# A change to a kernel

A Trainium2 kernel in raw Bass. Each change is traced through the code before it is run; then its result is given, and at the end why.

## The inputs

From the reference program:

~~~python
D_MODEL = 1024
BATCH = 1
SEQ = 256
DEPTH = 2
GRID_W = 64
CTX_LEN = 256
HEAD_DIM = 64
ATTN_SCALE = HEAD_DIM ** -0.5
CONV_A_CH = D_MODEL // 2
CONV_A_WIDTH = 31
CONV_B_CH = D_MODEL // 2
CONV_B_WIDTH = 3
CONV_SPLITS = [CONV_A_CH, 2 * CONV_A_CH, 2 * CONV_A_CH + CONV_B_CH, 2 * CONV_A_CH + 2 * CONV_B_CH]
CONV_IN_COLS = 2 * CONV_A_CH + 3 * CONV_B_CH
CONV_OUT_ROWS = CONV_A_CH + CONV_B_CH
GQA_Q_HEADS = (D_MODEL // 2) // HEAD_DIM
GQA_KV_HEADS = GQA_Q_HEADS // 4
NA_HEADS = (D_MODEL // 2) // HEAD_DIM
NA_WIN_ROWS = 8
NA_WIN_COLS = 16
Q_BLOCK = 128
ROPE_THETA = 10000.0
ROPE_AXIS_DIM = HEAD_DIM // 2
Q_COLS_C = GQA_Q_HEADS * HEAD_DIM
KV_COLS_C = GQA_KV_HEADS * HEAD_DIM
COLS_D = NA_HEADS * HEAD_DIM
ATTN_SPLITS = [Q_COLS_C, Q_COLS_C + KV_COLS_C, Q_COLS_C + 2 * KV_COLS_C,
               Q_COLS_C + 2 * KV_COLS_C + COLS_D, Q_COLS_C + 2 * KV_COLS_C + 2 * COLS_D]
ATTN_IN_COLS = Q_COLS_C + 2 * KV_COLS_C + 3 * COLS_D
N_GROUPS = 4
DEPTH_2 = 1
def setup_inputs(seed=0):
    out = dict(first_inputs(seed))
    for name, value in second_inputs(seed + 1).items():
        if name != "x":
            out[name + "_2"] = value
    return out
def setup_inputs(seed=0):
    import zlib
    import numpy as np
    out = dict(_drawn_inputs(seed))
    spreads = {}
    factors = {'ctx': 5.836,
     'ada_b': 4.859,
     'conv_a_dw_b': 8.0,
     'conv_a_ln_g': 8.0,
     'conv_a_ln_b': 8.0,
     'q_norm_g': 8.0,
     'k_norm_g': 8.0,
     'na_rel_bias': 8.0,
     'router_b1': 8.0,
     'router_b2': 8.0,
     'b_mod_2': 5.639,
     'norm1_g_2': 6.861,
     'ssm_a_re_2': 64.0,
     'ssm_a_im_2': 64.0,
     'ssm_log_dt_2': 64.0,
     'ssm_b_re_2': 64.0,
     'ssm_b_im_2': 64.0,
     'ssm_c_re_2': 64.0,
     'ssm_c_im_2': 64.0,
     'b_ssm_glu_2': 47.168,
     'kv_norm_g_2': 8.0,
     'idx_k_norm_g_2': 8.0,
     'norm2_g_2': 3.901}
    for name, (base, spread) in spreads.items():
        noise = np.random.default_rng([zlib.crc32(name.encode()), seed]).standard_normal(out[name].shape)
        drawn = base * np.exp(spread * noise) if base else spread * noise
        out[name] = jnp.asarray(drawn.astype(out[name].dtype))
    for name, factor in factors.items():
        out[name] = (out[name] * factor).astype(out[name].dtype)
    return out
~~~

## The kernel

This version passes the check below. Parts that the changes do not touch are left out, as marked.

~~~python
from contextlib import ExitStack
import numpy as np
import concourse.bass as bass
from concourse import mybir
ALU = mybir.AluOpType
ACT = mybir.ActivationFunctionType
F32 = mybir.dt.float32
F32R = mybir.dt.float32r
I32 = mybir.dt.int32
AX = mybir.AxisListType.X
P = 128
D = 1024
KD = D // P
SEQ = 256
TOK = 2 * SEQ
HD = 64
HEADS = 8
NE = 32
NG = 4
HID = 512
CAP = 32
# ... lines 22 to 25 left out
FFN = 2816
KF = FFN // P
# ... lines 28 to 34 left out
TAPS = 31
# ... lines 36 to 44 left out
ROUND = 12582912.0
# ... lines 46 to 62 left out
        self.sem, self.n = sem, 0
# ... lines 64 to 74 left out
    before = pieces[:EARLY]
# ... lines 76 to 81 left out
    after = cols(w["w_in_2"][0], [0, 512, 1024, 1476, 1988, 2500, 3012, 3524])
# ... lines 83 to 88 left out
    after = [None] * 2 + after[:4] + [None] * 2 + after[4:]
    return before, middle, after
def two_blocks(nc, w, out):
    before, middle, after = weight_chunks(w)
# ... lines 93 to 96 left out
    with ExitStack() as ctx:
        def sb(name, width, dt=F32):
            where[name] = -(-nc.sbuf_base // 32) * 32 + sum(widths.values()) * 4
            widths[name] = -(-width // 8) * 8
            return nc.alloc_sbuf_tensor_at(name, [P, width], dt, offset=where[name])
# ... lines 102 to 105 left out
        def sem(name):
            if name not in sems:
                sems[name] = ctx.enter_context(nc.semaphore(name))
            return sems[name]
# ... lines 110 to 112 left out
        b12 = sb("b12", 8192)
        b3 = sb("b3", B3)
        par = sb("par", PARAM_W)
        con = sb("con", CONST_W)
        ones_d = sb("ones_d", 32)
        ones_c = sb("ones_c", P)
        ones_m = sb("ones_m", 32)
        pick = sb("pick", P)
# ... lines 121 to 126 stand in the diff
        def v3(t, off, a, b):
            return t[:, off:off + a * b].rearrange("p (a b) -> p a b", a=a)
        def v4(t, off, a, b, c):
            return t[:, off:off + a * b * c].rearrange("p (a b c) -> p a b c", a=a, b=b)
        def pr(name, i=0, n=None):
            a, width = PARAM_AT[name]
            return par[:, a + i:a + (width if n is None else i + n)]
        def cn(name, i=0, n=None):
            a, width = CONST_AT[name]
            return con[:, a + i:a + (width if n is None else i + n)]
        X = v3(x_t, 0, KD, TOK)
        H = v3(h_t, 0, KD, TOK)
        ident = cn("ident")
        cond_s = v3(sm, 0, 8, 2)
        cond2_s = sm[:, 16:24]
        MOD = [v3(mods, 0, 48, 2), v3(mods, 96, 48, 2), v3(mods, 192, 48, 1)]
        def mod(i, part, k, src):
            return MOD[i][:, part * 8 + k, src:src + 1]
        def chunk(n, k, cols):
            return v3(ring, (n % RING) * SLOT, k, cols)
        v_full, v_free, a_full, a_free = sem("v_full"), sem("v_free"), sem("a_full"), sem("a_free")
        slot_loaded = [sem(f"slot_loaded{i}") for i in range(RING)]
        marks = {}
# ... lines 150 to 172 left out
        squares, cln_sq = v3(b12, 4096, KD, TOK), v3(b3, 0, 4, TOK)
        mean4, std4, inv4 = [b3[:, 4352 + P * i:4352 + P * (i + 1)] for i in range(3)]
        eps = {"ln": sm[:, 24:25], "cln": sm[:, 24:25], "rms": sm[:, 25:26]}
# ... lines 176 to 183 left out
        slot_a, slot_b = [b3[:, 3456 + 80 * i:3536 + 80 * i] for i in range(2)]
        h_q = b3[:, 3616:4640]
        diag = [b12[:, 6656:7168], b12[:, 7168:7680], b3[:, 3616:4128], b3[:, 4128:4640]]
        route, logit_t = v3(b3, 4640, 4, 36), b3[:, 4784:5040]
        sel, one1, one2, tmp32, ml = [v3(b3, 4784 + 128 * i, 4, NE) for i in range(5)]
# ... lines 189 to 194 stand in the diff
        prob = [[b3[:, 1024 + 1024 * j + 512 * i:1536 + 1024 * j + 512 * i] for i in range(2)] for j in range(3)]
        prob_t = [v3(b3, 4096 + 512 * i, 4, P) for i in range(2)]
        bias = ([h_t[:, 2048 + 384 * h:2432 + 384 * h] for h in range(5)] + [b12[:, 384 * h:384 * h + 384] for h in range(2)]
                + [b3[:, 5120:5504]])
        ident8 = b3[:, 5504:5632]
# ... lines 200 to 202 left out
        st = sm[:, 64:392]
        X2 = X[:, :, 0:SEQ]
        U = v3(h_t, 0, KD, SEQ)
# ... lines 206 to 222 left out
        p2_t = [v3(b3, 2048 + 256 * i, 2, P) for i in range(2)]
        q_lat = [b3[:, 2560 + 256 * i:2816 + 256 * i] for i in range(2)]
        lat_o = [b3[:, 3072 + 256 * i:3328 + 256 * i] for i in range(2)]
        atto = v3(h_t, 2048, 4, SEQ)
        relu4 = [v3(b3, 1536 + 1024 * t, 4, SEQ) for t in range(2)]
        reach = [P, SEQ]
        f_hid = v3(b12, 0, KF, SEQ)
        f_sil = v3(b3, 0, 4, SEQ)
        fin = v3(b12, 0, 2, D)
        block = ctx.enter_context(nc.Block())
        @block.tensor
        def _(pe):
            lane = {"v": 0, "a": 0}
            def group(which, emit, b=None):
                n = lane[which]
                full, free, banks = (v_full, v_free, V_BANKS) if which == "v" else (a_full, a_free, A_BANKS)
                if n >= 4:
                    pe.wait_ge(free, n - 3)
                emit(banks[n % 4]).then_inc(full, 1)
                lane[which] = n + 1
            def taken():
                pe.wait_ge(v_free, lane["v"])
                if lane["a"]:
                    pe.wait_ge(a_free, lane["a"])
# ... lines 247 to 254 left out
            def sum_k(o, lhs, rhs, nk, parts=()):
                for k in range(nk):
                    for event in parts:
                        pe.wait_ge(sem(event), k + 1)
                    last = pe.matmul(o, lhs(k), rhs(k), start=(k == 0), stop=(k == nk - 1))
# ... lines 260 to 275 left out
            def four_sums(b, ones, part, k, nk):
                w = part.shape[-1] // 4
                for j in range(4):
                    last = pe.matmul(b[32 * j:32 * j + 32, 0:w], ones, part[:, w * j:w * j + w],
                                     start=(k == 0), stop=(k == nk - 1), tile_position=(0, 32 * j))
                return last
            def spread_four(banks, src, w, full):
                for j in range(4):
                    pe.matmul(banks[j][:, 0:w], pick[32 * j:32 * j + 32, :], src[32 * j:32 * j + 32, 0:w],
                              start=True, stop=True, tile_position=(32 * j, 0)).then_inc(full, 1)
# ... lines 286 to 310 left out
            def transposes(b, pieces):
                for o, i in pieces:
                    last = pe.transpose(b[0:i.shape[-1], o:o + i.shape[0]], i, ident[0:i.shape[0], 0:i.shape[0]])
                return last
            def turn_state_weights(j):
                group("a", lambda b: transposes(b, [(P * i, s5w(4 * j + i)) for i in range(4)]))
            def moe(layer, tiles, pieces=((), (), ())):
# ... lines 318 to 349 left out
                def ranks(b):
                    for t in range(tiles + 1):
                        for s in range(min(t + 1, tiles)):
# ... lines 353 to 358 stand in the diff
                    for j in range(2, 4):
# ... lines 360 to 365 stand in the diff
                        turn_piece(p - 1)
                if pieces[2]:
# ... lines 368 to 373 left out
                def dispatch(b, part, buf):
                    for kk in range(2):
                        for t in range(tiles):
                            last = pe.matmul(b[:, kk * P:(kk + 1) * P], part(t, kk),
                                             b3[:, bass.ds(disp_at + t * P + buf, P)],
                                             start=(t == 0), stop=(t == tiles - 1))
                    last.then_inc(s["xq_full"], 1)
# ... lines 381 to 728 left out
            norm_sum("rms2", "squared", ones_d[:, :], [squares[:, k, 0:SEQ] for k in range(KD)])
            spread_inverse("rms2", SEQ)
            mark("ffn")
            for j in range(6):
                cols = min(512, FFN - 512 * j)
# ... lines 734 to 761 stand in the diff
            taken = Count(v_free)
            def done():
                if step.n:
                    dv.wait_ge(step.sem, step.n)
                if taken.n:
                    dv.wait_ge(v_free, taken.n)
            def full():
                dv.wait_ge(v_full, taken.n + 1)
                return V_BANKS[taken.n % 4]
            def do(ins):
                step(ins)
                done()
            def tt(o, a, b, op):
                return dv.tensor_tensor(o, a, b, op)
# ... lines 776 to 793 left out
            def banks_of(first, ntok):
                return v3(banks, 512 * first, 4, 512)[:, :, 0:ntok // 4]
            def four_full(ntok):
                dv.wait_ge(v_full, taken.n + 4)
                return banks_of(0, ntok)
# ... lines 799 to 815 left out
            def moe(layer, tiles):
# ... lines 817 to 825 left out
                step(dv.tensor_scalar(chunk_base, cn("iota", 0, 36), 64.0, None, ALU.mult))
# ... lines 827 to 859 left out
                tt(g[4], g[3], g[2], ALU.subtract).then_inc(sem(f"router_shift{layer}"), 1)
# ... lines 861 to 864 left out
                do(dv.tensor_scalar(g[6], g[5], 1.0, None, ALU.add))
                do(tt(g[6], g[6], g[1], ALU.mult))
# ... lines 867 to 884 stand in the diff
                step(dv.tensor_reduce(fl(g[0]), tm, AX, ALU.add))
                step(dv.tensor_reduce(fl(g[1]), m, AX, ALU.add))
                done()
                dv.sem_inc(sem(f"placed{layer}"), 1)
# ... lines 889 to 904 left out
                    dv.tensor_scalar(o, cn("iota", 0, width), slot_a[:, bass.ds(n, 1)], None, ALU.is_equal) \
                        .then_inc(s["disp_ready"], 1)
                    dv.wait_ge(s["disp_ready"], n * 2 + 1)
                    dv.scalar_tensor_tensor(o, cn("iota", 0, width), slot_b[:, bass.ds(n, 1)], o, ALU.is_equal, ALU.add) \
# ... lines 909 to 942 left out
            dv.memset(eps["rms"], RMS_EPS).then_inc(sem("ones"), 1)
# ... lines 944 to 959 left out
            dv.wait_ge(a_free, marks["mods"][1])
            add_bias(0, "ada_b0", 0, 2)
            scales(0, 1)
# ... lines 963 to 968 stand in the diff
            done()
            for m in range(4):
                dv.wait_ge(a_free, marks[f"conv1_{m}"][1])
# ... lines 972 to 975 left out
            for tap in range(TAPS):
                for m in range(4):
                    o = a_val[:, m, :].rearrange("p (s n) -> p s n", s=2)
                    src = ya_pad[:, m, :, tap:tap + SEQ]
                    wt = pr("dwa", m * TAPS + tap, 1)
# ... lines 981 to 1172 left out
            dv.wait_ge(a_free, marks["router_pieces1"][1])
            add_bias(2, "b_mod", 0, 3)
            scales(2, 1)
# ... lines 1176 to 1204 stand in the diff
            rms("rms1", "norm1", 1, sem("x_normed3"))
            for m in range(4):
                b = full()
# ... lines 1208 to 1363 left out
            def add_y(name, source, first):
                ready = Count(sem(f"{name}_ready"))
                for k in range(KD):
                    dv.wait_ge(source, first + k + 1)
                    ready(tt(X2[:, k, :], X2[:, k, :], U[:, k, :], ALU.add))
            add_y("rms2", a_free, marks["y_block2"][1] - 8)
            rms("rms2", "norm2", 4, sem("rms2_ready"))
            for m in range(KF):
# ... lines 1372 to 1382 stand in the diff
            def full():
                ac.wait_ge(a_full, taken.n + 1)
                return A_BANKS[taken.n % 4]
            def act(o, i, f, **kw):
                return ac.activation(o, i, f, **kw)
            def modulate(i, part, event, source=None):
                for k in range(KD):
                    if source:
                        ac.wait_ge(sem(source), k + 1)
                    ins = act(H[:, k, SEQ:TOK], X[:, k, SEQ:TOK], ACT.Identity, scale=mod(i, part + 1, k, 1),
                              bias=mod(i, part, k, 1))
                    ins.then_inc(sem(event), 1)
            def square(name, z, nk, sq, source):
                for k in range(nk):
                    if source == f"{name}_centred" and k == nk - 1:
                        ac.wait_ge(v_free, marks[f"{name}_mean"][0])
                    else:
                        ac.wait_ge(sem(source), k + 1)
                    act(sq[:, k, 0:z.shape[-1]], z[:, k, :], ACT.Square).then_inc(sem(f"{name}_squared"), 1)
            def take_mean(ntok):
                b = full()
                taken(act(mean4[:, 0:ntok // 4], b[:, 0:ntok // 4], ACT.Copy))
            def root(name, ntok):
                b = full()
                taken(act(std4[:, 0:ntok // 4], b[:, 0:ntok // 4], ACT.Sqrt, bias=eps[name[:-1]]))
            def scaled(name, k, nk):
                if k < nk - 1:
                    ac.wait_ge(sem(f"{name}_scaled"), k + 2)
                else:
                    ac.wait_ge(v_free, marks[f"{name}_inverse"][0])
            def gain(i, j, ntok, g_name, b_name, between=None):
# ... lines 1414 to 1418 left out
                for k in range(KD):
                    scaled(f"ln{i}", k, KD)
                    act(X[:, k, 0:ntok], X[:, k, 0:ntok], ACT.Identity, scale=pr(g_name, 8 * j + k, 1),
                        bias=pr(b_name, 8 * j + k, 1)).then_inc(sem(f"x_normed{i}"), 1)
# ... lines 1423 to 1426 left out
            def gated(i, part, ntok, o):
                for m in range(KD):
                    b = full()
                    for src in range(ntok // SEQ):
                        ins = act(o[:, m, src * SEQ:(src + 1) * SEQ], b[:, src * SEQ:(src + 1) * SEQ], ACT.Copy,
                                  scale=mod(i, part, m, src))
                    taken(ins)
            def moe(layer, tiles, pieces=((), (), ())):
# ... lines 1435 to 1467 left out
                def take_quarter(n, b, at):
                    ac.wait_ge(s["xq_full"], n + 1)
                    act(xe_wide[:, bass.ds(at, 256)], b[:, 0:256], ACT.Copy).then_inc(s["xq_taken"], 1)
                wide = xe_wide.rearrange("p (b k s) -> p b k s", b=2, k=KD)
                def take_xe(n, buf, c):
                    ac.wait_ge(s["xq_taken"], n + 4)
                    src = wide[:, bass.ds(buf, 1), :, bass.ds(c * CAP, CAP)].rearrange("p b k s -> p (b k) s")
                    act(xe, src, ACT.Copy).then_inc(s["xe_taken"], 1)
                def take_h(q):
                    src = h_tok[:, 0:tiles, :].rearrange("p t (d k) -> p t k d", k=KD)[:, :, bass.ds(q * 2, 2), :]
                    act(v4(h_q, 0, 4, 2, P)[:, 0:tiles], src, ACT.Copy) \
                        .then_inc(s["hq_ready"], 1)
                for q in range(4):
                    take_quarter(q, bank[q], 256 * q)
                take_xe(0, 0, 0)
                for i in range(4):
                    b = full()
# ... lines 1485 to 1491 stand in the diff
                    act(silu_g, bank[0][:, 0:P], ACT.Silu).then_inc(s["gate_taken"], 1)
                    take_quarter(n + 4, bank[3], ((n + 4) % 8) * 256)
                    ac.wait_ge(s["hidt_full"], n + 1)
                    act(hid_t, bank[0][:, 0:P], ACT.Copy).then_inc(s["hidt_taken"], 1)
                    take_xe(n + 1, (n + 1) % 8 // 4, (n + 1) % 4)
                    take_h((n + 1) % 4)
                    ac.wait_ge(s["y_full"], n + 1)
                    act(y_sb, bank[2][:, 0:256], ACT.Copy).then_inc(s["y_taken"], 1)
                ac.wait_ge(sem(f"moe_done{layer}"), 1)
                for k in range(KD):
                    for src in range(ntok // SEQ):
                        ins = act(H[:, k, src * SEQ:(src + 1) * SEQ], acc[:, k, src * SEQ:(src + 1) * SEQ], ACT.Copy,
                                  scale=mod(layer, 5, k, src))
                    ins.then_inc(sem(f"y_moe{layer}"), 1)
# ... lines 1506 to 1509 left out
            act(sm[:, 0:16], pr("cond"), ACT.Silu).then_inc(sem("cond_ready"), 1)
            act(cond2_s, pr("cond2"), ACT.Silu).then_inc(sem("cond_ready"), 1)
            ac.wait_ge(sem("dve_step"), 2)
            ac.wait_ge(sem("cond_ready"), 2)
            act(cond_pad[:, :, 0:2], cond_s, ACT.Copy).then_inc(sem("cond_padded"), 1)
            act(cond_pad[:, :, 2:3], cond2_s.unsqueeze(2), ACT.Copy).then_inc(sem("cond_padded"), 1)
# ... lines 1516 to 1534 left out
            ac.wait_ge(v_free, 4)
            ac.wait_ge(a_free, taken.n)
            modulate(0, 0, "h_a0")
            p = EARLY
            for j, (dst, f) in enumerate(((None, None), (a_sig, ACT.Sigmoid), (c_gate, ACT.Copy), (None, None),
                                          (b_gate, ACT.Copy))):
                for m in range(4):
                    if dst is not None:
                        b = full()
                        taken(act(dst[:, m, :], b[:, :], f))
                    if m % 2 and j < 4:
                        piece_step(p)
                        p += 1
            take_turned(11)
            take_mean(TOK)
            square("cln", a_val, 4, cln_sq, "cln_centred")
            root("cln_", TOK)
            for m in range(4):
                scaled("cln", m, 4)
                act(a_val[:, m, :], a_val[:, m, :], ACT.Silu, scale=pr("cln_g", m, 1), bias=pr("cln_b", m, 1)) \
                    .then_inc(sem("conv_ya"), 1)
            ac.wait_ge(sem("mods_ready"), 2)
            gated(0, 2, TOK, H)
            gain(0, 0, TOK, "ln1_g", "ln1_b")
            modulate(0, 3, "h2_a0", "x_normed0")
            moe(0, 4, ROUTER0)
            take_piece(18)
            take_piece(19)
            gain(1, 0, TOK, "ln2_g", "ln2_b", lambda: take_piece(20))
# ... lines 1564 to 1566 left out
            act(dt, pr("log_dt"), ACT.Exp).then_inc(sem("dt_ready"), 1)
# ... lines 1568 to 1571 left out
            act(sinv, turn, ACT.Sin, scale=TWO_PI).then_inc(sem("angle_done"), 1)
            act(cosv, cosv, ACT.Sin, scale=TWO_PI).then_inc(sem("angle_done"), 1)
# ... lines 1574 to 1584 left out
            def exponentials(u):
                for i in range(2):
# ... lines 1587 to 1593 left out
                    act(prob[u % 3][i], bank[2 * (u % 2) + i][:, :], ACT.Exp, scale=SCALE, bias=st[:, 72 + at:73 + at],
                        accum_out=st[:, 80 + at:81 + at]).then_inc(sem("exp_done"), 1)
            exponentials(0)
            for u in range(17):
# ... lines 1598 to 1600 left out
                    continue
                for i in range(2):
                    ac.wait_ge(sem("pt_full"), 2 * u - 1 + i)
                    if u >= 2:
                        ac.wait_ge(sem("o_full"), u - 1)
                    act(prob_t[i].rearrange("p k n -> p (k n)"), bank[4 + i][:, :], ACT.Copy).then_inc(sem("pt_taken"), 1)
            gated(1, 2, SEQ, y_gated)
            gain(2, 1, SEQ, "ln1_g", "ln1_b")
            moe(1, 2, ROUTER1)
            gain(3, 1, SEQ, "ln2_g", "ln2_b")
            ac.wait_ge(sem("x_normed3"), KD)
            square("rms1", X2, KD, squares, "x_normed3")
# ... lines 1613 to 1685 left out
            for u in range(16):
# ... lines 1687 to 1693 left out
                taken(act(p2_t[t].rearrange("p k n -> p (k n)")[:, 0:reach[t]], b[:, 0:reach[t]], ACT.Copy))
                if u % 2 and u < 13:
                    piece_step(LATENT[u // 2])
            take_values(7)
            take_turned(LATENT[-1])
            ac.wait_ge(sem("merged"), 1)
            gated(2, 2, SEQ, U)
            square("rms2", X2, KD, squares, "rms2_ready")
            root("rms2", SEQ)
            shift("rms2", 3, "u2_ready")
            for m in range(KF):
                b = full()
# ... lines 1706 to 1720 stand in the diff
            def do(ins):
                step(ins)
                po.wait_ge(step.sem, step.n)
            for layer, tiles in ((0, 4), (1, 2)):
                ntok = tiles * P
                s = {k: sem(f"{k}{layer}") for k in ("comb_ready", "part_full")}
                po.wait_ge(sem(f"h_copied{layer}"), 2 * tiles)
                for k in range(KD):
                    po.memset(acc[:, k, 0:ntok], 0.0).then_inc(sem("sums_cleared"), 1)
                po.memset(comb_t[:, 0:ntok], 0.0).then_inc(s["comb_ready"], 1)
                do(po.tensor_copy(slot_id, lane))
                po.wait_ge(sem(f"placed{layer}"), 1)
                g = [small[:, 4 * i:4 * i + tiles] for i in (0, 1, 6, 5)]
                for i in range(4):
                    po.tensor_tensor(v3(diag[i], 0, tiles, P), ident.unsqueeze(1).broadcast_to([P, tiles, P]),
# ... lines 1736 to 1742 stand in the diff
                    po.tensor_scalar(weighed[:, :, 0:ntok], spread[:, 0:2, 0:ntok], slot_id, None, ALU.is_equal) \
                        .then_inc(weigh_step, 1)
                    po.wait_ge(weigh_step, n * 3 + 1)
                    po.tensor_tensor(weighed[:, :, 0:ntok], weighed[:, :, 0:ntok], spread[:, 2:4, 0:ntok], ALU.mult) \
                        .then_inc(weigh_step, 1)
                    po.tensor_scalar(slot_id, slot_id, float(CAP), None, ALU.add).then_inc(weigh_step, 1)
                    po.wait_ge(weigh_step, n * 3 + 3)
                    po.wait_ge(s["part_full"], n * KD + KD)
                    po.tensor_tensor(comb_t[:, 0:ntok], weighed[:, 0, 0:ntok], weighed[:, 1, 0:ntok], ALU.add) \
                        .then_inc(s["comb_ready"], 1)
                    po.wait_ge(s["comb_ready"], n + 2)
                if layer == 0:
                    po.wait_ge(sem("rope_done"), 1)
                    po.tensor_scalar(ident8, ident, 1.0 / SCALE, None, ALU.mult).then_inc(sem("bias_ready"), 1)
                    for h in range(HEADS):
                        po.wait_ge(sem("bias_in"), 16 * 2 * HEADS)
                        z = bias[h].rearrange("p (r c) -> p r c", r=6)
                        ins = po.tensor_tensor(z, z, cn("window").unsqueeze(1).broadcast_to([P, 6, 64]), ALU.add)
# ... lines 1761 to 1780 left out
        def _(sp):
# ... lines 1782 to 1797 left out
            def load_bias():
                sp.wait_ge(v_full, marks["heads_turned"][0])
                sp.wait_ge(a_full, marks["heads_turned"][1])
                for h in range(HEADS):
                    for rr in range(2):
                        src = w["row_bias"][h, :, 1 - rr:7 - rr, :].rearrange("q r c -> q (r c)")
                        sp.dma_start(bias[h][64 * rr:64 * rr + 64, :], src).then_inc(sem("bias_in"), 16)
            def experts(layer):
                n0 = start[f"moe{layer}"]
                ws = [w["expert_w_gate"][layer].rearrange("e (p k) n -> e p k n", p=P),
                      w["expert_w_up"][layer].rearrange("e (p k) n -> e p k n", p=P),
                      w["expert_w_down"][layer].rearrange("e (k p) n -> e p k n", p=P)]
                for j in range(6):
                    v, a = read_by[n0 + j - RING]
                    sp.wait_ge(v_full, v)
# ... lines 1813 to 1827 stand in the diff
            def after_experts(layer, name, chunks):
                total, finished = experts(layer)
                for j in range(RING):
                    if chunks[j] is None:
                        continue
                    sp.wait_ge(finished[j % 3], total[j // 3])
                    load(start[name] + j, chunks[j])
                straight_from(name, chunks, RING)
            def straight_from(name, chunks, first):
                for j in range(first, len(chunks)):
# ... lines 1838 to 1842 left out
                    if chunks[j - RING] is None:
                        sp.wait_ge(sem("scan_done"), 8)
                    else:
                        v, a = read_by[n - RING]
                        sp.wait_ge(v_full, v)
                        if a:
                            sp.wait_ge(a_full, a)
                    load(n, chunks[j])
            straight("before", before)
# ... lines 1852 to 1861 stand in the diff
def packed_params(a):
    def cols(v):
# ... lines 1864 to 1902 left out
        ident=np.eye(P), before=p[:, None] < p[None, :], iota=np.broadcast_to(n, (P, SEQ)), cos=tab(np.cos), sin=tab(np.sin),
        window=np.where((kc >= first) & (kc < first + 16), 0.0, NEG),
        causal=(n[None, None, :] <= (p[:, None, None] + P * np.arange(2)[None, :, None])).reshape(P, 512),
        rev=np.broadcast_to(NE - np.arange(NE), (P, NE)), rev4=np.broadcast_to(NG - np.arange(NG), (P, NG)),
# ... lines 1907 to 1923 left out
~~~

## The check

Each version is built for the chip and then run in the instruction-level simulator with its race detector on. The run must end, and the outputs must be finite and agree with the reference within bounds. A version can fail by a data race, a semaphore race, a deadlock, NaN or inf, wrong values, a read of memory that it has not written, or a refusal by the build. The simulator fills memory that was never written with NaN and refuses most reads of bytes that still belong to an earlier tile. The race detector takes semaphore waits and drains, with what follows from them, as order. Queue order serves between TensorE's matmuls and transposes, except in the row-tile case below; on another engine it does not order a compute instruction's write after an earlier compute instruction's read, whatever the distance. It also counts as data races, when nothing orders them, two engines on one PSUM bank and 32-partition quadrant, reads included; two matmuls from different row tiles of one tiling mode into one bank and quadrant; and two Pool instructions in which different Q7 cores both read or both write the same 16 partitions, the cores being counted from each operand's start partition. A wait on an engine's compute instruction covers its earlier compute instructions. Most reads of SBUF or PSUM bytes last written under another tensor's name are refused, padding included.

## Change 1, to the kernel above

~~~diff
--- before.py
+++ after.py
@@ -121,6 +121,7 @@
         mods = sb("mods", 96 + 96 + 48)
         sm = sb("sm", 392)
         cum = sb("cum", NE + 1 + 7, I32)
+        expert_at = sb("expert_at", NE, I32)
         banks = ctx.enter_context(nc.psum_tensor("bank", [P, 8 * 512], F32))
         bank = [banks[:, 512 * i:512 * i + 512] for i in range(8)]
         V_BANKS, A_BANKS = bank[:4], bank[4:]
@@ -189,6 +190,10 @@
         slot_e, nch = v3(b3, 5424, 4, NE), [b3[:, 5552 + 32 * i:5584 + 32 * i] for i in range(3)]
         small, chunk_base = b3[:, 5648:5776], b3[:, 5776:5812]
         slot_id, lane = b3[:, 5812:5813], sm[:, 26:27]
+        n_chunks, key, later = [b3[:, 3616 + 40 * i:3649 + 40 * i] for i in range(3)]
+        ahead, here, product, base_diag = [b3[:, 3744 + 32 * i:3776 + 32 * i] for i in range(4)]
+        order = sm[:, 30:63]
+        expert_rank, place, place_end, base = [b3[:, 3872 + i:3873 + i] for i in range(4)]
         q_tok, kv_tok, kd_t = v3(b12, 0, 2, 512), v3(b12, 1024, 4, 256), v3(b12, 2048, 4, TOK)
         vd_tok, qd_t, qc_t = v3(b12, 4096, 4, 512), v3(b12, 6144, 4, SEQ), v3(b12, 7168, 4, SEQ)
         kc_t = v3(b3, 0, 2, TOK)
@@ -353,6 +358,10 @@
                             tri = cn("before") if s == t else ones_c[:, :]
                             last = pe.matmul(b[:, NE * t:NE * t + NE], tri, sel[:, s, :],
                                              start=(s == 0), stop=(s == min(t, tiles - 1)))
+                    if layer == 0:
+                        for s in range(tiles):
+                            last = pe.matmul(b[0:NE, NE * tiles + NE:NE * tiles + NE + 1], sel[:, s, :], ones_c[:, 0:1],
+                                             start=(s == 0), stop=(s == tiles - 1))
                     return last
                 group("v", ranks)
                 if layer == 1:
@@ -360,6 +369,16 @@
                         turn_state_weights(j)
                 for p in pieces[1]:
                     turn_piece(p)
+                if layer == 0:
+                    pe.wait_ge(sem("later_ready"), 1)
+                    group("v", lambda b: pe.matmul(b[:, 0:NE + 1], n_chunks[0:NE, NE:NE + 1].broadcast_to([NE, P]),
+                                                   later[0:NE, :], start=True, stop=True))
+                    pe.wait_ge(sem("base_ready"), 1)
+                    def bases(b):
+                        pe.matmul(b[:, 0:NE], ones_c[0:NE, :], base_diag[0:NE, :], start=True, stop=True)
+                        return pe.matmul(b[:, 64:64 + NE], sm[0:NE, 26:27].broadcast_to([NE, P]), here[0:NE, :],
+                                         start=True, stop=True)
+                    group("v", bases)
                 for i, p in enumerate(pieces[2]):
                     piece(p)
                     if i:
@@ -734,28 +753,42 @@
                 channel_out(n + 12 + 2 * j, "a", lambda k: U[:, k, :], KD, cols, SEQ, () if j else ["u2_ready"])
                 channel_out(n + 13 + 2 * j, "v", lambda k: U[:, k, :], KD, cols, SEQ)
             taken()
-            for c in range(6):
+            def down_chunk(c):
                 loaded(n + 24 + c)
-                ks = range(4 * c, min(4 * c + 4, KF))
-                wt = chunk(n + 24 + c, len(ks), D)
-                for kk, k in enumerate(ks):
+                return chunk(n + 24 + c, min(4, KF - 4 * c), D)
+            def down(m, k, wt):
+                return pe.matmul(bank[m][:, 0:SEQ], wt[:, k % 4, m * P:(m + 1) * P], f_hid[:, k, :],
+                                 start=(k == 0), stop=(k == KF - 1))
+            def turn_rows(k):
+                pe.wait_ge(sem("x_gained"), k + 1)
+                for t in range(2):
+                    last = pe.transpose(bank[1 + 2 * (k // 4) + t][:, P * (k % 4):P * (k % 4) + P],
+                                        U[:, k, t * P:(t + 1) * P], ident)
+                    if k % 4 == 3:
+                        last.then_inc(sem("final_full"), 1)
+            def mean_square(k):
+                pe.wait_ge(sem("rms3_squared"), k + 1)
+                for t in range(2):
+                    last = pe.matmul(bank[0][:, t:t + 1], squares[:, k, t * P:(t + 1) * P], ones_d[:, 0:1],
+                                     start=(k == 0 and t == 0), stop=(k == KD - 1))
+                return last
+            for c in range(4):
+                wt = down_chunk(c)
+                for k in range(4 * c, 4 * c + 4):
                     for m in range(KD):
-                        last = pe.matmul(bank[m][:, 0:SEQ], wt[:, kk, m * P:(m + 1) * P], f_hid[:, k, :],
-                                         start=(k == 0), stop=(k == KF - 1))
-                        if k == KF - 1:
-                            last.then_inc(sem("down_full"), 1)
-            for k in range(KD):
-                pe.wait_ge(sem("rms3_squared"), k + 1)
-                last = four_sums(bank[0], ones_d[:, :], squares[:, k, 0:SEQ], k, KD)
+                        down(m, k, wt)
+            ends = [down_chunk(c) for c in range(4, 6)]
+            for m in range(KD):
+                for k in range(16, KF):
+                    last = down(m, k, ends[k // 4 - 4])
+                last.then_inc(sem("down_full"), 1)
+                if m >= 3:
+                    turn_rows(m - 3)
+                    mean_square(m - 3)
+            for k in range(5, KD):
+                turn_rows(k)
+                last = mean_square(k)
             last.then_inc(sem("rms3_full"), 1)
-            pe.wait_ge(sem("rms3_inverse"), 1)
-            spread_four(A_BANKS, inv4, SEQ // 4, sem("rms3_full"))
-            for t in range(2):
-                for half in range(2):
-                    pe.wait_ge(sem("final_ready"), 4 * half + 4)
-                    b = bank[1 + 2 * t + half]
-                    transposes(b, [(P * kk, X2[:, 4 * half + kk, t * P:(t + 1) * P]) for kk in range(4)]) \
-                        .then_inc(sem("final_full"), 1)
         @block.vector
         def _(dv):
             step = Count(sem("dve_step"))
@@ -867,18 +900,48 @@
                 do(dv.reciprocal(fl(g[6]), fl(g[6])))
                 do(tt(g[5], g[5], g[6], ALU.mult))
                 b = full()
-                counts = b[:, NE * tiles:NE * (tiles + 1)]
-                do(dv.tensor_scalar(nch[0], counts, 1.0 / CAP, 0.5 - 0.5 / CAP, ALU.mult, ALU.add))
-                do(dv.tensor_scalar(nch[0], nch[0], ROUND, ROUND, ALU.add, ALU.subtract))
-                do(dv.tensor_scalar(nch[0], nch[0], 1.0, None, ALU.max))
-                do(dv.tensor_tensor_scan(nch[2], nch[1], nch[0], 0.0, ALU.mult, ALU.add))
-                step(dv.tensor_copy(cum[:, 1:NE + 1], nch[2]))
-                do(tt(nch[0], nch[2], nch[0], ALU.subtract))
-                dv.sem_inc(sem(f"table_ready{layer}"), 1)
                 se = slot_e[:, 0:tiles, :]
-                taken(dv.scalar_tensor_tensor(se, nch[0].unsqueeze(1).broadcast_to([P, tiles, NE]), float(CAP),
-                                              v3(b, 0, tiles, NE), ALU.mult, ALU.add))
-                done()
+                if layer == 0:
+                    counts = b[:, NE * tiles:NE * (tiles + 1) + 1]
+                    do(dv.tensor_scalar(n_chunks, counts, 1.0 / CAP, 0.5 - 0.5 / CAP, ALU.mult, ALU.add))
+                    do(dv.tensor_scalar(n_chunks, n_chunks, ROUND, ROUND, ALU.add, ALU.subtract))
+                    do(dv.tensor_scalar(n_chunks, n_chunks, 1.0, None, ALU.max))
+                    do(dv.scalar_tensor_tensor(key, n_chunks, 64.0, order, ALU.mult, ALU.add))
+                    do(dv.tensor_scalar(ahead, key[:, 0:NE], key[:, NE:NE + 1], None, ALU.is_gt))
+                    do(dv.tensor_reduce(expert_rank, ahead, AX, ALU.add))
+                    step(dv.tensor_scalar(place_end, expert_rank, -2.0, 2.0 * NE, ALU.mult, ALU.add))
+                    do(dv.tensor_scalar(place, expert_rank, 2.0, -1.0, ALU.mult, ALU.add))
+                    do(dv.tensor_scalar(place, place, place_end, 0.0, ALU.min, ALU.max))
+                    dv.tensor_scalar(later, cn("iota", 0, NE + 1), place, None, ALU.is_gt).then_inc(sem("later_ready"), 1)
+                    step(dv.tensor_copy(se, v3(b, 0, tiles, NE)))
+                    do(dv.tensor_scalar(here, cn("iota", 0, NE), place, None, ALU.is_equal))
+                    dv.wait_ge(v_full, taken.n + 2)
+                    starts = V_BANKS[(taken.n + 1) % 4]
+                    do(tt(product, here, starts[:, 0:NE], ALU.mult))
+                    do(dv.tensor_reduce(base, product, AX, ALU.add))
+                    dv.tensor_scalar(base_diag, ident[:, 0:NE], base, None, ALU.mult).then_inc(sem("base_ready"), 1)
+                    dv.tensor_copy(cum[:, 0:NE + 1], starts[:, 0:NE + 1]).then_inc(sem("table_ready0"), 1)
+                    dv.wait_ge(v_full, taken.n + 3)
+                    bases = V_BANKS[(taken.n + 2) % 4]
+                    step(dv.scalar_tensor_tensor(se, bases[:, 0:NE].unsqueeze(1).broadcast_to([P, tiles, NE]), float(CAP),
+                                                 se, ALU.mult, ALU.add))
+                    dv.tensor_copy(expert_at[:, :], bases[:, 64:64 + NE]).then_inc(sem("table_ready0"), 1)
+                    dv.wait_ge(sem("table_ready0"), 2)
+                    done()
+                    taken.n += 3
+                    dv.sem_inc(v_free, 3)
+                else:
+                    counts = b[:, NE * tiles:NE * (tiles + 1)]
+                    do(dv.tensor_scalar(nch[0], counts, 1.0 / CAP, 0.5 - 0.5 / CAP, ALU.mult, ALU.add))
+                    do(dv.tensor_scalar(nch[0], nch[0], ROUND, ROUND, ALU.add, ALU.subtract))
+                    do(dv.tensor_scalar(nch[0], nch[0], 1.0, None, ALU.max))
+                    do(dv.tensor_tensor_scan(nch[2], nch[1], nch[0], 0.0, ALU.mult, ALU.add))
+                    step(dv.tensor_copy(cum[:, 1:NE + 1], nch[2]))
+                    do(tt(nch[0], nch[2], nch[0], ALU.subtract))
+                    dv.sem_inc(sem(f"table_ready{layer}"), 1)
+                    taken(dv.scalar_tensor_tensor(se, nch[0].unsqueeze(1).broadcast_to([P, tiles, NE]), float(CAP),
+                                                  v3(b, 0, tiles, NE), ALU.mult, ALU.add))
+                    done()
                 step(tt(tm, o1, se, ALU.mult))
                 step(tt(m, o2, se, ALU.mult))
                 done()
@@ -963,6 +1026,11 @@
             dv.tensor_copy(st[:, 0:1], mods[:, 0:1]).then_inc(sem("mods_ready"), 1)
             dv.wait_ge(sem("mods_ready"), 1)
             modulate(0, 0, "h_v0")
+            do(dv.tensor_copy(order[:, 0:NE], cn("rev")))
+            do(dv.tensor_scalar(order[:, 0:2], order[:, 0:2], 4096.0, None, ALU.add))
+            do(dv.tensor_scalar(order[:, NE:NE + 1], lane, 2.0, 4096.0, ALU.is_lt, ALU.mult))
+            do(tt(order[:, NE:NE + 1], order[:, NE:NE + 1], lane, ALU.subtract))
+            do(dv.tensor_scalar(order[:, NE:NE + 1], order[:, NE:NE + 1], float(NE), None, ALU.add))
             for m in range(4):
                 b = full()
                 taken(dv.tensor_copy(a_val[:, m, :], b[:, :]))
@@ -1176,29 +1244,17 @@
             residual(3, H, SEQ, sem("y_moe1"), 0)
             block_norm(3, SEQ)
             def rms(name, gain, i_scale, source):
-                gains = pr(gain)
-                if i_scale is not None:
-                    gains = st[:, 0:8]
-                    do(tt(gains, pr(gain), MOD[2][:, 8 * i_scale:8 * i_scale + 8, 0], ALU.mult))
-                if name == "rms3":
-                    dv.wait_ge(sem("rms3_root"), 1)
-                else:
-                    dv.wait_ge(a_free, marks[f"{name}_squared"][1])
-                dv.reciprocal(inv4[:, 0:SEQ // 4], std4[:, 0:SEQ // 4]) \
-                    .then_inc(sem("rms3_inverse" if name == "rms3" else f"{name}_scaled"), 1)
+                gains = st[:, 0:8]
+                do(tt(gains, pr(gain), MOD[2][:, 8 * i_scale:8 * i_scale + 8, 0], ALU.mult))
+                dv.wait_ge(a_free, marks[f"{name}_squared"][1])
+                dv.reciprocal(inv4[:, 0:SEQ // 4], std4[:, 0:SEQ // 4]).then_inc(sem(f"{name}_scaled"), 1)
                 dv.wait_ge(source, KD)
-                if name == "rms3":
-                    dv.wait_ge(sem("rms3_full"), 5)
-                    b = banks_of(4, SEQ)
-                else:
-                    b = four_full(SEQ)
+                b = four_full(SEQ)
                 for k in range(KD):
-                    o = (X2 if i_scale is None else U)[:, k, :].rearrange("p (b c) -> p b c", b=4)
+                    o = U[:, k, :].rearrange("p (b c) -> p b c", b=4)
                     z = X2[:, k, :].rearrange("p (b c) -> p b c", b=4)
                     ins = dv.scalar_tensor_tensor(o, z, gains[:, k:k + 1], b, ALU.mult, ALU.mult)
-                    if i_scale is None:
-                        ins.then_inc(sem("final_ready"), 1)
-                    elif k < KD - 1:
+                    if k < KD - 1:
                         ins.then_inc(sem(f"{name}_scaled"), 1)
                     else:
                         four_taken(ins)
@@ -1372,11 +1428,19 @@
                 b = full()
                 dv.wait_ge(a_free, marks["ffn"][1] + m + 1)
                 taken(tt(f_hid[:, m, :], f_sil[:, m % 4, :], b[:, 0:SEQ], ALU.mult))
-            add_y("rms3", sem("y_ffn"), 0)
-            rms("rms3", "final", None, sem("rms3_ready"))
+            for k in range(KD):
+                dv.wait_ge(sem("down_full"), k + 1)
+                dv.scalar_tensor_tensor(X2[:, k, :], bank[k][:, 0:SEQ], mod(2, 5, k, 0), X2[:, k, :], ALU.mult, ALU.add) \
+                    .then_inc(sem("x_final"), 1)
+                dv.wait_ge(sem("x_final"), k + 1)
+                dv.tensor_scalar(U[:, k, :], X2[:, k, :], pr("final", k, 1), None, ALU.mult).then_inc(sem("x_gained"), 1)
+            dv.wait_ge(sem("rms3_root"), 1)
+            dv.reciprocal(st[:, 8:10], st[:, 12:14]).then_inc(sem("rms3_inverse"), 1)
+            dv.wait_ge(sem("rms3_inverse"), 1)
+            dv.wait_ge(sem("final_full"), 4)
             for t in range(2):
-                dv.wait_ge(sem("final_full"), 2 * t + 1)
-                dv.tensor_copy(fin[:, t, 0:512], bank[1 + 2 * t][:, :]).then_inc(sem("fin_v"), 1)
+                dv.tensor_scalar(fin[:, t, 0:512], bank[1 + t][:, :], st[:, 8 + t:9 + t], None, ALU.mult) \
+                    .then_inc(sem("fin_v"), 1)
         @block.scalar
         def _(ac):
             taken = Count(a_free)
@@ -1485,7 +1549,7 @@
                     taken(act(spread[:, i, 0:ntok], b[:, 0:ntok], ACT.Copy))
                 act(y_sb, cn("iota"), ACT.Copy, scale=0.0).then_inc(s["y_taken"], 1)
                 take_h(0)
-                ac.wait_ge(sem(f"table_ready{layer}"), 1)
+                ac.wait_ge(sem(f"table_ready{layer}"), 1 if layer else 2)
                 total = ac.value_load(cum[0:1, NE:NE + 1], min_val=1, max_val=MOST)
                 with ac.Fori(0, total) as n:
                     ac.wait_ge(s["gate_full"], n + 1)
@@ -1706,15 +1770,13 @@
                 if m >= 4:
                     ac.wait_ge(v_free, marks["ffn"][0] + m - 3)
                 taken(act(f_sil[:, m % 4, :], b[:, 0:SEQ], ACT.Silu))
-            for m in range(KD):
-                ac.wait_ge(sem("down_full"), m + 1)
-                act(U[:, m, :], bank[m][:, 0:SEQ], ACT.Copy, scale=mod(2, 5, m, 0)).then_inc(sem("y_ffn"), 1)
-            square("rms3", X2, KD, squares, "rms3_ready")
+            act(st[:, 20:21], eps["rms"], ACT.Sqrt)
+            square("rms3", X2, KD, squares, "x_final")
             ac.wait_ge(sem("rms3_full"), 1)
-            act(std4[:, 0:SEQ // 4], bank[0][:, 0:SEQ // 4], ACT.Sqrt, bias=eps["rms"]).then_inc(sem("rms3_root"), 1)
+            act(st[:, 12:14], bank[0][:, 0:2], ACT.Sqrt, bias=eps["rms"]).then_inc(sem("rms3_root"), 1)
+            ac.wait_ge(sem("rms3_inverse"), 1)
             for t in range(2):
-                ac.wait_ge(sem("final_full"), 2 * t + 2)
-                act(fin[:, t, 512:1024], bank[2 + 2 * t][:, :], ACT.Copy).then_inc(sem("fin_a"), 1)
+                act(fin[:, t, 512:1024], bank[3 + t][:, :], ACT.Copy, scale=st[:, 8 + t:9 + t]).then_inc(sem("fin_a"), 1)
         @block.gpsimd
         def _(po):
             step = Count(sem("pool_step"))
@@ -1736,7 +1798,7 @@
                                      g[i].unsqueeze(2).broadcast_to([P, tiles, P]), ALU.mult) \
                         .then_inc(sem(f"diag_ready{layer}"), 1)
                 po.wait_ge(a_free, marks[f"spread{layer}"][1])
-                po.wait_ge(sem(f"table_ready{layer}"), 1)
+                po.wait_ge(sem(f"table_ready{layer}"), 1 if layer else 2)
                 total = po.value_load(cum[0:1, NE:NE + 1], min_val=1, max_val=MOST)
                 weigh_step = sem(f"weigh_step{layer}")
                 with po.Fori(0, total) as n:
@@ -1813,15 +1875,18 @@
                     if a:
                         sp.wait_ge(a_full, a)
                     load(n0 + j, ws[j % 3][j // 3])
-                sp.wait_ge(sem(f"table_ready{layer}"), 1)
+                sp.wait_ge(sem(f"table_ready{layer}"), 1 if layer else 2)
                 finished = [sem(f"{k}{layer}") for k in ("gate_full", "up_full", "y_full")]
                 with sp.Fori(1, NE // 2) as pair:
                     for j in range(2):
                         done = sp.value_load(cum[0:1, bass.ds(pair * 2 + (j - 1), 1)], min_val=1, max_val=MOST)
+                        expert = pair * 2 + j
+                        if layer == 0:
+                            expert = sp.value_load(expert_at[0:1, bass.ds(pair * 2 + j, 1)], min_val=0, max_val=NE - 1)
                         for i in range(3):
                             c = n0 + 3 * j + i
                             sp.wait_ge(finished[i], done)
-                            src = ws[i][bass.ds(pair * 2 + j, 1)].rearrange("e p k n -> (e p) k n")
+                            src = ws[i][bass.ds(expert, 1)].rearrange("e p k n -> (e p) k n")
                             sp.dma_start(chunk(c, src.shape[1], src.shape[2]), src).then_inc(slot_loaded[c % RING], 16)
                 total = [sp.value_load(cum[0:1, i:i + 1], min_val=1, max_val=MOST) for i in (NE - 1, NE)]
                 return total, finished
@@ -1852,10 +1917,11 @@
             after_experts(0, "middle", middle)
             after_experts(1, "after", after)
             o = out[0].rearrange("(t p) d -> p t d", p=P)
-            sp.wait_ge(sem("fin_v"), 2)
-            sp.wait_ge(sem("fin_a"), 2)
-            sp.dma_start(o, fin).then_inc(sem("stored"), 16)
-            sp.wait_ge(sem("stored"), 16)
+            for t in range(2):
+                sp.wait_ge(sem("fin_v"), t + 1)
+                sp.wait_ge(sem("fin_a"), t + 1)
+                sp.dma_start(o[:, t, :], fin[:, t, :]).then_inc(sem("stored"), 16)
+            sp.wait_ge(sem("stored"), 32)
 _WHOLE = ["x", "ctx", "ada_w", "w_mod_2", "conv_w_in", "conv_w_out", "attn_w_in", "attn_w_out",
           "expert_w_gate", "expert_w_up", "expert_w_down", "w_in_2", "w_ssm_glu_2", "w_attn_proj_2", "w_out_2",
           "w_ffn_gate_2", "w_ffn_up_2", "w_ffn_down_2"]
~~~

### Trace

1. Hunks in order.
   - New int32 tensor `expert_at` (32 columns).
   - Views in `b3` at 3616-3875, and `order` = `sm[:, 30:63]`.
   - `ranks` gains a layer-0 group at column 160 of partitions 0-31.
   - Two further "v" groups for layer 0, behind `later_ready` and `base_ready`.
   - The down projection is rewritten: chunks 4 and 5 go m by m, with `turn_rows` and `mean_square` interleaved over banks 0-4.
   - DVE layer-0 routing computes a permutation of experts and takes three V banks together.
   - `order` is initialised.
   - `rms` loses its rms3 case.
   - The DVE tail uses `x_final`, `x_gained` and `rms3_inverse`, then scales `fin`.
   - ACT, Pool and SP wait for `table_ready0` = 2; SP also loads the expert index.
   - The ACT tail squares X2 and takes a two-column root.
   - The output is stored in two DMAs.

2. Column 160 in `ranks`. With tiles = 4, the tile results and counts fill columns 0-159, and the new sum is `NE * tiles + NE` = 160, output `b[0:NE, ...]`. Its `start=(s == 0)` clears the written bits of quadrant 0 of that bank. Are earlier sums damaged? By the Trainium skill's PSUM page the flag clears bits and not data, and the earlier groups are finished. DVE reads column 160 on all 128 partitions, and rows 32-127 hold older bytes of the same tensor. The later matmuls take only `n_chunks[0:NE...]`, `later[0:NE, :]`, `here[0:NE, :]` and `base_diag[0:NE, :]`, so those rows do not reach a result.

3. The permutation. `order` row: 32-e, plus 4096 for e<2. `order[:, NE]`: 4096 if lane<2, minus lane, plus 32, the same value, if lane is the partition index on rows 0-31 (its write is left out). Keys are unique since chunks are scaled by 64. Rank 0: max(min(-1, 64), 0) = 0. Rank 1: min(1, 62) = 1. Rank 2: 3. Rank 16: min(31, 32) = 31. Rank 17: min(33, 30) = 30. Rank 31: min(61, 2) = 2. Places 0-31 are each hit once, and experts 0 and 1 keep places 0 and 1, matching the six preloaded slots.

4. Starts and bases. `later[e, n]` is n > place(e), so the matmul gives the exclusive prefix for n = 0..32: `starts[0]` = 0 and `starts[32]` is the total. The former `cum[:, 1:]` held the inclusive sums, so the meaning of `cum[i]` is unchanged. `base_diag` by ones broadcasts base(e) to all partitions. Columns 64-95 give lane times `here`, the expert at each place. Does the second start in that bank hurt columns 0-31? That group is complete and its data stay.

5. Counts for V banks. DVE waits `taken.n + 1`, `+ 2`, `+ 3`, while PE needs only `free >= n - 3` for each, which earlier releases meet. `later_ready` comes before PE's second group, `base_ready` before the third. `dv.sem_inc(v_free, 3)` follows `done()`, and the base reads are waited through `step` and `table_ready0` = 2. No cycle. `cum` is written before the first increment and `expert_at` before the second; SP waits for 2 before loading either. PE's own wait on the table is in left-out lines.

6. `b3` reuse. `n_chunks` 3616-3648, `key` 3656-3688, `later` 3696-3728, four blocks 3744-3871, scalars 3872-3875: disjoint. `diag[2]` covers 3616-4127, and Pool writes it after `placed0`, which follows DVE's `done()` and so both PE groups' completion. Earlier users of that range are in left-out lines.

7. Down projection, chunks 0-3: k = 0..15 for all eight banks. Then m by m, k = 16..21, with `last.then_inc(sem("down_full"), 1)`. At m = 0 `down_full` becomes 1; DVE reads bank 0, writes `X2[:, 0, :]`, and raises `x_final` to 1, then `x_gained` to 1. PE meanwhile runs m = 1, 2, 3.

8. At m = 3 PE calls `turn_rows(0)`: `pe.wait_ge(sem("x_gained"), k + 1)`, value 1. The output is `bank[1 + 2 * (k // 4) + t][:, P * (k % 4):...]`, so bank 1 columns 0-127 for t = 0 and bank 2 columns 0-127 for t = 1. Who has read these banks by then? Bank 1's sum is read by DVE in its k = 1 trip: `dv.scalar_tensor_tensor(X2[:, k, :], bank[k][:, 0:SEQ], ...)`. That trip is issued after the instruction that raises `x_gained` to 1. Bank 2 is read in the k = 2 trip. `x_gained` = 1 proves only that bank 0 was read.

9. Can another wait give the missing order? The `down_full` waits order DVE behind PE's sums, the other direction. `mean_square(0)` comes after the transposes in issue, and its `rms3_squared` wait is again 1. The last free wait stands in `taken()`, before the down projection. So the transpose into bank 1 and DVE's read of bank 1 columns 0-255 are unordered, on overlapping bytes and all quadrants. The same holds for bank 2, which would need `x_gained` = 3. The Trainium skill's PSUM page says two engines on one bank and quadrant at once collide, and nothing arbitrates. If the transpose lands first, the down sum is overwritten as well.

10. The other half: `turn_rows(4)` writes banks 3 and 4 behind `x_gained` = 5, which proves banks 0-4 read. `mean_square(0)` writes bank 0 after `rms3_squared` = 1, which follows `x_final` = 1 and so the read of bank 0. In `mean_square` only t = 0 of k = 0 starts; column 1 finds its bit clear and overwrites. Those close.

11. ACT squares. `squares` is `v3(b12, 4096, KD, TOK)`, so square 0 writes `b12` 4096-4351. `f_hid` is `v3(b12, 0, KF, SEQ)`, so `f_hid[:, 16]` is the same 4096-4351. Square 0 waits for `x_final` = 1, which needs only m = 0 finished, while PE reads `f_hid[:, 16]` for m = 1..7. Square 1 writes 4608-4863 = `f_hid[:, 18]`, square 2 writes 5120-5375 = `f_hid[:, 20]`. Did the old order have this? There k = 21 was last for every m, and 5376-5631 falls in the unused half of a square's 512-column stride, so it was safe. The m-major order takes that away: a second unordered pair, PE read against ACT write, unless a left-out line rebinds `squares`.

12. Remaining tail. `fin` covers `b12` 0-2047; DVE writes after `final_full` = 4, and ACT after `rms3_inverse`. The root needs `rms3_full`, raised by PE's last matmul. MATMULs complete in program order by the TensorE page, so all transposes are done by then. Both readers are on different banks (1, 2 against 3, 4). SP waits t + 1 on both halves and 32 at the end. No hang is seen.

13. Weighing. The routing closes on the printed lines, and the tail has two missing orders. Bank 1 and bank 2 are overwritten behind a wait that covers bank 0 only, and the squares overwrite `f_hid` rows still being read. Both are missing on every schedule. Wrong values could follow, but the race detector should meet the unordered accesses first. The forecast is a data race in the final down projection.

Verdict before the run: it fails with a data race (chance of passing: 3 in 100).

### Result

The version failed with a data race.

~~~text
RaceCondition: Single-core race (core 0)
WRITE(b12_52) without proper synchronization with prior op READ(b12_52) which is PE instruction #11691, but this WRITE is only synchronized with PE instructions through #11684.
Prior Instruction I-5317 :  PE Matmult out=[dt.float32@bank_set+1024:[[4096, 128], [1, 256]]] in=[dt.float32@b12_52_set+4096:[[8192, 128], [1, 256]], dt.float32@ring_49_set+16640:[[24576, 128], [1, 128]]] start_tensor_calc=False stop_tensor_calc=False tile_size=(128, 128) tile_position=(0, 0) 
Current Instruction I-9350 : ACT Activation wait:S[x_final]>=1 out=[dt.float32@b12_52_set+4096:[[8192, 128], [1, 256]]] in=[dt.float32@x_t_50_set:[[4096, 128], [1, 256]], 0, 1, 0] func=ActivationFunctionType.Square  update:S[rms3_squared]++1
~~~

## Trying a fix

Step 11's pair: I-9350, held by `x_final` >= 1, is square 0. PE #11684 ends m = 0; #11691, seven later, is m = 2 (`bank_set+1024`) reading `f_hid[:, 16]` at `b12_52_set+4096`. The squares need separate columns. Steps 8-9's missing order is mended too.

~~~diff
--- before.py
+++ after.py
@@ -235,4 +235,5 @@
         f_sil = v3(b3, 0, 4, SEQ)
         fin = v3(b12, 0, 2, D)
+        end_squares = v3(b12, KF * SEQ, KD, SEQ)
         block = ctx.enter_context(nc.Block())
         @block.tensor
@@ -761,5 +762,5 @@
                                  start=(k == 0), stop=(k == KF - 1))
             def turn_rows(k):
-                pe.wait_ge(sem("x_gained"), k + 1)
+                pe.wait_ge(sem("x_gained"), max(k + 1, 3))
                 for t in range(2):
                     last = pe.transpose(bank[1 + 2 * (k // 4) + t][:, P * (k % 4):P * (k % 4) + P],
@@ -770,5 +771,5 @@
                 pe.wait_ge(sem("rms3_squared"), k + 1)
                 for t in range(2):
-                    last = pe.matmul(bank[0][:, t:t + 1], squares[:, k, t * P:(t + 1) * P], ones_d[:, 0:1],
+                    last = pe.matmul(bank[0][:, t:t + 1], end_squares[:, k, t * P:(t + 1) * P], ones_d[:, 0:1],
                                      start=(k == 0 and t == 0), stop=(k == KD - 1))
                 return last
@@ -1772,5 +1773,5 @@
                 taken(act(f_sil[:, m % 4, :], b[:, 0:SEQ], ACT.Silu))
             act(st[:, 20:21], eps["rms"], ACT.Sqrt)
-            square("rms3", X2, KD, squares, "x_final")
+            square("rms3", X2, KD, end_squares, "x_final")
             ac.wait_ge(sem("rms3_full"), 1)
             act(st[:, 12:14], bank[0][:, 0:2], ACT.Sqrt, bias=eps["rms"]).then_inc(sem("rms3_root"), 1)
~~~

The final squares take `b12` columns 5632-7679, past all 22 rows of `f_hid` and inside 8192. Waiting for `x_gained` >= 3 proves banks 1 and 2 read; PE has issued the sums for m = 0..3 by then, so no cycle arises. Earlier users of those columns stand partly in left-out lines, but `x_final` brings DVE's and PE's history with it. A fault hidden later in the tail is the main remaining risk. Chance of passing: 86 in 100.

The patched version stopped with an error in the simulator.

~~~text
RuntimeError: I-5400: start=False matmul into bank outside an open accumulation group in that PSUM bank (none started, already stopped, or the data belongs to another group): missing start=True?
~~~

### A second try, on top of the first

The race is gone and a fault it hid now shows; nothing in the first patch touches a group flag. Counting waits as instructions from I-5317 (m = 2, k = 16), m = 3 ends at I-5328. Each of m = 4..7 adds six sums, and each turned k adds six instructions: wait, two transposes, wait, two matmuls. So k = 7 spans I-5395 to I-5400, and I-5400 is `mean_square(7)` at t = 1. Both columns share the one group that k = 0, t = 0 opens in bank 0, yet `stop=(k == KD - 1)` already closes it at t = 0, I-5399. Column 1's last addend then finds no open group. The stop must come on t = 1 only. A second start would clear column 0's bits in mid-sum.

~~~diff
--- before.py
+++ after.py
@@ -772,5 +772,5 @@
                 for t in range(2):
                     last = pe.matmul(bank[0][:, t:t + 1], end_squares[:, k, t * P:(t + 1) * P], ones_d[:, 0:1],
-                                     start=(k == 0 and t == 0), stop=(k == KD - 1))
+                                     start=(k == 0 and t == 0), stop=(k == KD - 1 and t == 1))
                 return last
             for c in range(4):
~~~

One start and one stop now bracket all 16 matmuls of the pair of columns; the fifteen before I-5400 were accepted, including column 1's first write on cleared bits. `rms3_full` still rises on the last matmul, after the stop, so ACT reads a closed group. The sums themselves do not change. What remains is the unrun end of the tail: the root, the scaled copies into `fin` and the two stores, whose waits close on the printed lines. Chance of passing: 88 in 100.

The patched version passed the check.

The run confirms the whole patch under the check; the patched version was not run on a chip. Separate square columns cure the race without adding order, and one stop for both columns cures the group fault. The wait for `x_gained` >= 3 holds the first two turns until banks 1 and 2 are read; no run tested it alone. Another place to mend is the ranking of experts 0 and 1.

## Why change 1 failed

The deciding rule, from the check: a wait on DVE's `x_final` orders ACT only behind the PE instructions that came before the `down_full` increment DVE had seen. In the passing kernel k = 21 came last for all m, and 5376-5631 lies in the unused half of square 2's stride.

The second fault's rule is the simulator's, as the message puts it: in this kernel a matmul with `start=False` needs an open group in its bank, on the quadrants it writes, and a stop there closes it. Before the change `four_sums` gave each of its four sums its own quadrant, start and stop.

A chip is exposed to the race too: the Trainium skill's architecture page calls unsynced access to one memory by two engines a real hazard. The second fault is different: on trn2 hardware the flag on a group's last matmul has no observable effect, so the second patch only satisfies the simulator's rule.

The trace in hindsight. The forecast was right, and step 11 decided it. Its doubt about a left-out rebinding of `squares` is settled by the write at `b12` +4096.

Steps 8 and 9 name a second missing order, on banks 1 and 2. No message shows it. The patched version supplies it with `max(k + 1, 3)`.

Step 10 holds for column 1's first write but misses its last: `stop=(k == KD - 1)` came once per column in one shared group. So "Those close" goes too far, and step 13 leaves this fault out.

One sentence of step 3 goes too far: that experts 0 and 1 keep places 0 and 1. Both get the same 4096, so if expert 1 has more chunks than expert 0 its key is the larger, it takes rank 0 and place 0, and the two no longer match the preloaded slots. Step 13's claim that the routing closes rests on that sentence. The patched version leaves those lines as they are, and its pass covers only the inputs of the check. Steps 3, 5 and 6 leaned in part on left-out lines (lane's contents, PE's table wait, earlier users of the range).

To carry over. When a matmul accumulation is reordered from k-outer to m-outer so that early outputs finish sooner, recheck each buffer overlaid on an operand: the first output's completion no longer means that the rows before the last k are read for the other outputs. Where two sums share one accumulation group in a bank, put the stop on the last matmul of both.
